# A change to a kernel

A Trainium2 kernel in Tile. Each change is traced through the code before it is run; then its result is given, and at the end why.

## The inputs

From the reference program:

~~~python
D_MODEL = 1024
BATCH = 1
SEQ = 1024
DEPTH = 1
CHUNK = 128
GM_GROUPS = 8
GM_WIDTH = 512
GM_GROUP_DIM = GM_WIDTH // GM_GROUPS
N_HEADS = 8
N_KV_HEADS = 2
HEAD_DIM = 64
Q_PER_KV = N_HEADS // N_KV_HEADS
Q_WIDTH = N_HEADS * HEAD_DIM
KV_WIDTH = N_KV_HEADS * HEAD_DIM
WINDOW = 128
BLOCK = 128
N_BRANCH = 2
D_FF = ((-(-8 * D_MODEL // 3) + 255) // 256) * 256
IN_WIDTH = 2 * GM_WIDTH + Q_WIDTH + 2 * KV_WIDTH + N_BRANCH * D_MODEL
N_MOD = 6
EPS = 1e-6
NEG_INF = -1e30
kernel_name = "hybrid_gmlp_swa_alibi_adaln_encoder"
_drawn_inputs = setup_inputs
def setup_inputs(seed: int = 0) -> dict:
    key = jax.random.key(seed)
    ks = jax.random.split(key, 20)
    f32 = jnp.float32
    def nrm(k, shape, scale):
        return jax.random.normal(k, shape, f32) * scale
    def gain(k, shape):
        return 1.0 + 0.02 * jax.random.normal(k, shape, f32)
    L, D = DEPTH, D_MODEL
    return {
        "x": nrm(ks[0], (BATCH, SEQ, D), 1.0),
        "c": nrm(ks[1], (BATCH, D), 1.0),
        "w_ada": nrm(ks[2], (L, D, N_MOD * D), 0.5 * D ** -0.5),
        "b_ada": nrm(ks[3], (L, N_MOD * D), 0.02),
        "norm1_g": gain(ks[4], (L, D)),
        "w_in": nrm(ks[5], (L, D, IN_WIDTH), D ** -0.5),
        "gm_v_g": gain(ks[6], (L, GM_WIDTH)),
        "gm_w_s": nrm(ks[7], (L, GM_GROUPS, CHUNK, CHUNK), CHUNK ** -0.5),
        "gm_b_s": gain(ks[8], (L, GM_GROUPS, CHUNK)),
        "q_norm_g": gain(ks[9], (L, HEAD_DIM)),
        "k_norm_g": gain(ks[10], (L, HEAD_DIM)),
        "attn_sink": nrm(ks[11], (L, N_HEADS), 0.5),
        "w_a": nrm(ks[12], (L, GM_WIDTH, D), GM_WIDTH ** -0.5),
        "w_b": nrm(ks[13], (L, Q_WIDTH, D), Q_WIDTH ** -0.5),
        "w_o": nrm(ks[14], (L, D, D), D ** -0.5),
        "norm2_g": gain(ks[15], (L, D)),
        "w_ffn_in": nrm(ks[16], (L, D, 2 * D_FF), D ** -0.5),
        "w_ffn_out": nrm(ks[17], (L, D_FF, D), D_FF ** -0.5),
    }
def setup_inputs(seed=0):
    import zlib
    import numpy as np
    out = dict(_drawn_inputs(seed))
    spreads = {}
    factors = {'b_ada': 2.792,
     'norm1_g': 8.0,
     'gm_v_g': 8.0,
     'gm_b_s': 8.0,
     'q_norm_g': 8.0,
     'k_norm_g': 8.0,
     'attn_sink': 8.0,
     'norm2_g': 8.0}
    for name, (base, spread) in spreads.items():
        noise = np.random.default_rng([zlib.crc32(name.encode()), seed]).standard_normal(out[name].shape)
        drawn = base * np.exp(spread * noise) if base else spread * noise
        out[name] = __import__('jax').numpy.asarray(drawn.astype(out[name].dtype))
    for name, factor in factors.items():
        out[name] = (out[name] * factor).astype(out[name].dtype)
    return out
~~~

## The kernel

This version passes the check below. Parts that the changes do not touch are left out, as marked.

~~~python
from contextlib import ExitStack
import concourse.bass as bass
import concourse.tile as tile
from concourse import mybir
from concourse.masks import make_identity
from concourse._compat import with_exitstack
F32 = mybir.dt.float32
F32R = mybir.dt.float32r
BF16 = mybir.dt.bfloat16
AF = mybir.ActivationFunctionType
ALU = mybir.AluOpType
AX = mybir.AxisListType
PSUM = bass.MemoryType.PSUM
P = 128
D = 1024
S = 1024
KT = D // P
HALF = 512
NT = HALF // P
NB = S // P
GW = 512
GROUPS = 8
HD = 64
NH = 8
# ... lines 25 to 28 left out
EPS = 1e-6
NEG = -1e30
UNIT = 1024
FA, FB, FC = 2, 1, 4
# ... lines 33 to 56 left out
):
# ... lines 58 to 70 left out
    V, A, G, T = (Engine(e) for e in (nc.vector, nc.scalar, nc.gpsimd, nc.tensor))
    pool = lambda name, bufs=1, **kw: tc.tile_pool(name=name, bufs=bufs, **kw)
    const = ctx.enter_context(pool("const"))
    wpool = ctx.enter_context(pool("wpool", 3))
    mid = ctx.enter_context(pool("mid", 12))
    t2 = ctx.enter_context(pool("t2", 4))
# ... lines 77 to 82 left out
    def nm(s):
        n_names[0] += 1
        return f"{s}_{n_names[0]}"
    def mm_bank():
        return psum.tile([P, 512], F32, tag="mm", name=nm("mm"))
    def at_bank():
        return psum.tile([P, 512], F32, tag="at", name=nm("at"))
    def tmp(dt=F32):
        return t2.tile([P, 512], dt, tag="t2", name=nm("t2"))
    def stream(tag):
        return t2.tile([P, 512], F32, tag=tag, name=nm(tag), bufs=2)
    def midt(dt, shape):
        return mid.tile([P, 2048], dt, tag="mid", name=nm("mid")).rearrange(
            "p (a b) -> p a b", a=shape
        )
# ... lines 98 to 100 left out
    def jt(dt, shape):
# ... lines 102 to 104 left out
    def sm(n, name):
        return small.tile([P, n], F32, tag=name, name=nm(name))
    def load(dst, src):
        tc.keep_in_program_order(nc.sync.dma_start(dst, src))
    def store(dst, src):
        nc.gpsimd.dma_start(dst, src)
    def astore(dst, src):
        ins = nc.scalar.dma_start(dst, src)
        if in_order[0]:
            tc.keep_in_program_order(ins)
    def after(ins, prev):
        if prev is not None:
            tc.add_manual_dep(
                ins.ins, prev.ins.name,
                mybir.DependencyInfo(mybir.DependencyClass.NoSync, mybir.DependencyReason.DATA),
                reason="issue order")
        return ins
    def raw_unit(src):
        if callable(src):
            return src()
        r = wpool.tile([P, UNIT], F32, tag="raw", name=nm("raw"))
        load(r, src)
        return r
    def unit(src, eng=None, raw=None):
        r = raw if raw is not None else raw_unit(src)
        if isinstance(r, tuple):
            r, sums = r
            sums()
        h = wpool.tile([P, UNIT], F32R, tag="wh", name=nm("wh"))
        l = wpool.tile([P, UNIT], F32R, tag="wl", name=nm("wl"))
        A.copy(h, r)
        (eng or V).tensor_tensor(l, r, h.bitcast(F32), op=ALU.subtract)
        return h, l
    def mm3(out, a, b, first, last):
        T.matmul(out, a[0], b[0], start=first, stop=False)
        T.matmul(out, a[0], b[1], start=False, stop=False)
        T.matmul(out, a[1], b[0], start=False, stop=last)
    ident = const.tile([P, P], F32, tag="ident", name="ident")
# ... lines 143 to 148 left out
    V.tensor_scalar(zeros, ones, 0.0, None, op0=ALU.mult)
    nhalf = const.tile([P, 16], F32, tag="nhalf", name="nhalf")
# ... lines 151 to 154 left out
    bada, g1c, g2c, bsT = cc[:, :48], cc[:, 48:56], cc[:, 56:64], cc[:, 64:72]
    badap = const.tile([P, 48], F32, tag="badap", name="badap")
    def load_cond():
        crow = wpool.tile([P, UNIT], F32, tag="raw", name="crow")[0:1, :]
# ... lines 159 to 172 left out
    def ada_dot(r, col):
        V.scalar_tensor_tensor(
            out=r, in0=r, scalar=1.0, in1=silu_c, op0=ALU.mult, op1=ALU.mult,
            accum_out=acc_mod[:, col : col + 1],
# ... lines 177 to 187 left out
    def ada_pair(k):
        r = midt(F32, 2)
        load(r.rearrange("p a b -> p (a b)"), w_ada1[k])
        return r
    x1d = dram.tile([D, S], F32, tag="x1d", name="x1d")
    NP = NF // 2
    wS = dram.tile([NP, P, 4 * HALF], F32, tag="wS", name="wS")
    tA = dram.tile([NP, P, 4 * HALF], F32, tag="tA", name="tA")
    tB = dram.tile([NP, P, 4 * HALF], F32, tag="tB", name="tB")
# ... lines 197 to 206 stand in the diff
    attp = apool_ctx.enter_context(pool("attp", 6))
    silu_c = cpool.tile([P, D], F32, tag="c", name="silu_c")
    rows = apool.tile([P, GW + 2 * HD + NH], F32, tag="rows", name="rows")
    vgain, gq, gk = rows[:, :GW], rows[:, GW : GW + HD], rows[:, GW + HD : GW + 2 * HD]
    sinkb = rows[:, GW + 2 * HD :]
    gqk = apool.tile([P, HD], F32, tag="gqk", name="gqk")
    nsink = apool.tile([P, NH], F32, tag="nsink", name="nsink")
    bias = apool.tile([P, NH, 384], BF16, tag="bias", name="bias")
    def attention_constants():
        load(rows, rowv.partition_broadcast(P))
        tc.keep_in_program_order(V.scalar_tensor_tensor(
            out=gqk, in0=gq, scalar=HD ** -0.5, in1=gk, op0=ALU.mult, op1=ALU.mult))
        V.tensor_scalar(nsink, sinkb, -1.0, None, op0=ALU.mult)
    def bias_base():
        d0, d1 = tmp()[:, :384], tmp()[:, :384]
        G.iota(d0, pattern=[[1, 384]], base=-P, channel_multiplier=-1,
               allow_small_or_imprecise_dtypes=True)
        V.tensor_scalar(d1, d0, -1.0, None, op0=ALU.mult)
        V.tensor_tensor(d0, d0, d1, op=ALU.max)
        V.tensor_scalar(d1, d0, float(P), NEG, op0=ALU.is_gt, op1=ALU.mult)
# ... lines 227 to 235 left out
        T.matmul(bank, zero, one.unsqueeze(1).to_broadcast([P, 4, P]), start=True, stop=False)
# ... lines 237 to 240 left out
    def col_rstd(ss, n, r):
        pt = at_bank()
# ... lines 243 to 263 left out
        V.scalar_tensor_tensor(out=dst, in0=src, scalar=mod[:, sc + k : sc + k + 1], in1=rb,
                               op0=ALU.mult, op1=ALU.mult)
        A.activation(hH, dst, AF.Identity, bias=shift)
        V.scalar_tensor_tensor(out=hL, in0=dst, scalar=shift, in1=hH.bitcast(F32),
                               op0=ALU.add, op1=ALU.subtract)
    def split(src, dh, dl, eng=None):
        A.copy(dh, src)
        (eng or V).tensor_tensor(dl, src, dh.bitcast(F32), op=ALU.subtract)
# ... lines 272 to 300 left out
    def k_transpose(i, kds):
        n = len(kds)
        pt = at_bank()
# ... lines 304 to 307 left out
        src = pt[:, : NKV * n * P].rearrange("p (h t) -> p h t", h=NKV)
        cols = slice(i * P, (i + n) * P)
# ... lines 310 to 315 left out
        V.tensor_reduce(out=ms, in_=qq.rearrange("p (h d) -> p h d", d=HD), axis=AX.X, op=ALU.add)
# ... lines 317 to 322 left out
        V.tensor_tensor(q3, q3, r.unsqueeze(2).to_broadcast([P, NH, HD]), op=ALU.mult)
# ... lines 324 to 328 left out
            qhl = attp.tile([P, 512], F32R, tag="pt", name=nm("qhl"), bufs=6)
# ... lines 330 to 333 left out
    def q_transpose(qhls, qdst):
        for g, qhl in enumerate(qhls):
            pt = at_bank()
# ... lines 337 to 345 left out
    def scores(b, koff, kv, qs):
        lo, nsb, c0 = window(b, koff)
        n = nsb * P
        kc = slice(lo * P, lo * P + n)
# ... lines 350 to 363 left out
    def exps(lbs, nmx, es, kv):
        V.tensor_tensor(es, sinkb[:, kv * QPK : (kv + 1) * QPK], nmx, op=ALU.add)
        den = sm(QPK, "den")
        for j in range(QPK):
            act[0] = after(A.activation(lbs[j], lbs[j], AF.Exp, bias=nmx[:, j : j + 1], scale=-1.0,
                                        accum_out=den[:, j : j + 1]), act[0])
# ... lines 370 to 372 left out
        V.tensor_tensor(den, den, es, op=ALU.add)
# ... lines 374 to 376 left out
    def transposed(lbs):
        pts = []
        for c in range(0, lbs[0].shape[-1], P):
            pt = at_bank()
            for j in range(QPK):
                T.transpose(pt[:, j * P : (j + 1) * P], lbs[j][:, c : c + P], ident)
            pH = attp.tile([P, 512], F32R, tag="pt", name=nm("pH"), bufs=6)
            pL = attp.tile([P, 512], F32R, tag="pt", name=nm("pL"), bufs=6)
# ... lines 385 to 387 left out
    def values(b, koff, kv, pts, vts, i, oH, oL):
        lo = window(b, koff)[0]
        po = at_bank()
        for sb, pt in enumerate(pts):
# ... lines 392 to 400 left out
        cols = slice(i * P, (i + 1) * P)
        split(o.rearrange("p (j t) -> p j t", t=P), oH[rows, :, cols], oL[rows, :, cols], G)
    EARLY = 6
    Q = HALF
# ... lines 405 to 409 left out
        V.tensor_tensor(l, r, h.bitcast(F32), op=ALU.subtract)
# ... lines 411 to 417 left out
    sums = []
    spare = []
    outs = []
# ... lines 421 to 426 left out
    def ada_next(n):
        for _ in range(n):
            if ada_queue:
                col, gain = ada_queue.pop(0)
                ada_dot(raw_unit(w_ada2[col - GT1]), col)
                ada_end(col, gain)
    def ada_two():
# ... lines 434 to 436 left out
        r = jt(F32, 2)
        load(r, w_ada2[i : i + 2].rearrange("a p b -> p a b"))
        for a in range(2):
            col, gain = ada_queue.pop(0)
            ada_dot(r[:, a, :], col)
            ada_end(col, gain)
    def x_rows(hf, k):
        return xT[k * P : (k + 1) * P, hf * HALF : (hf + 1) * HALF]
    def flat(t):
# ... lines 446 to 455 stand in the diff
            next_x["ms"] = sm(8, "xms")
        t, c = i // 2, i % 2
        xk = stream("hs")
        load(xk, xr[t * P : (t + 1) * P, c * 512 : (c + 1) * 512])
        A.activation(xk, xk, AF.Square, accum_out=next_x["ms"][:, i : i + 1])
    def x_rstd():
        m = next_x["ms"].rearrange("p (t c) -> p t c", c=2)
        s = sm(4, "xs4")
        V.tensor_tensor(s, m[:, :, 0], m[:, :, 1], op=ALU.add)
        rstd(s, NT, rcol[1])
    shd = const.tile([P, 8], F32, tag="shd", name="shd")
    dsh, nsh = shd[:, :4], shd[:, 4:]
    blk = {}
    def lows(t, src):
        V.tensor_tensor(flat(t[1]), flat(src), flat(t[0]).bitcast(F32), op=ALU.subtract)
    def block_sums(k, hH, hL):
        if k == 0:
            for i, (name, src) in enumerate((("a0", x0d), ("a1", x0d), ("b0", x1sd), ("b1", x1sd))):
                blk[name] = midt(F32, 4)
                load(blk[name], src[i % 2 * 4 : i % 2 * 4 + 4].rearrange("a p b -> p a b"))
            blk["B22"] = (hH[1], hL[1])
            V.tensor_tensor(dsh, mod[:, SH1 + 4 : SH1 + 8], mod[:, SH1 : SH1 + 4], op=ALU.subtract)
            V.tensor_scalar(nsh, mod[:, SH1 + 4 : SH1 + 8], -1.0, None, op0=ALU.mult)
            return
        a0, a1, b0, b1 = (blk[x] for x in ("a0", "a1", "b0", "b1"))
        if k == 1:
            V.tensor_tensor(flat(b1), flat(b1), flat(b0), op=ALU.subtract)
        elif k < 4:
            if k == 2:
                blk["T3"] = (midt(F32R, 4), midt(F32R, 4))
            t = blk["T3"]
            for i in (0, 1) if k == 2 else (2, 3):
                A.activation(t[0][:, i, :], b1[:, i, :], AF.Identity, bias=dsh[:, i : i + 1])
                V.scalar_tensor_tensor(out=t[1][:, i, :], in0=b1[:, i, :], scalar=dsh[:, i : i + 1],
                                       in1=t[0][:, i, :].bitcast(F32), op0=ALU.add,
                                       op1=ALU.subtract)
        elif k == 4:
# ... lines 493 to 502 stand in the diff
            V.scalar_tensor_tensor(out=flat(b1), in0=flat(b1), scalar=-1.0, in1=flat(a0),
                                   op0=ALU.mult, op1=ALU.subtract)
            store(n2d[0], flat(b1))
    def half(hf):
        base = hf * NT
        koff = 0 if hf == 0 else NT - 1
        if hf == 0:
            in_order[0] = True
            xt = [midt(F32, 1) for _ in range(3)]
            xt = [xt[k // 3][:, 0, k % 3 * 640 : (k % 3 + 1) * 640] for k in range(KT)]
            hl4 = midt(F32R, 16)
            base_bias = bias_base()
            build_bias(*base_bias, range(7))
            A.activation(sm(QPK, "es"), ones[:, :QPK], AF.Silu)
            crow = load_cond()
            for k in range(KT):
                load(xt[k], xT[k * P : (k + 1) * P, :640])
            r = ada_pair(0)
            wq0, wk0 = raw_unit(w_q[0]), raw_unit(w_kv[0])
# ... lines 522 to 552 left out
            hH = [hid(), hid()]
            hL = [hid(), hid()]
        else:
            hH, hL = h_next
# ... lines 557 to 565 left out
        for k in range(KT):
# ... lines 567 to 607 left out
            q_parts = [(qps[t], sts[t], wq, oq, 512, True, True) for t in range(NT)]
            k_parts = [(kps[t], ksts[t], wk, ok, 256, hf == 1 or t == 4, hf == 1 or t % 2 or t == 4)
                   for t in range(nkv)]
            for group in ((q_parts, k_parts) if k == 4 else (q_parts + k_parts,)):
                for e in range(2):
                    for ps, st, w, o, n, first, last in group:
                        if e == 0:
                            T.matmul(ps, st[0], w[0][:, o : o + n], start=k == 0 and first, stop=False)
                            T.matmul(ps, st[0], w[1][:, o : o + n], start=False, stop=False)
                        else:
                            T.matmul(ps, st[1], w[0][:, o : o + n], start=False,
                                     stop=bool(k == KT - 1 and last))
            if k % 2 == 1 and k < KT - 1:
                wq = wq_next
        in_order[0] = False
        if hf == 0:
            attention_constants()
        vts = {}
        if hf == 1:
# ... lines 627 to 635 stand in the diff
            (V.tensor_copy if t % 2 else A.copy)(qraw[:, t, :], qps[t])
        kraw, banks = [], []
        for b in range(3):
            w = 512 if hf == 0 and b < 2 else 256
            r = attp.tile([P, 512], F32, tag="pt", name=nm("kraw"), bufs=6)
# ... lines 641 to 695 stand in the diff
        def next_raw():
            if srcs:
                ahead.append(raw_unit(srcs.pop(0)))
        def prepare(eng=G):
            if not ahead:
                next_raw()
            if ahead:
                units.append(unit(None, eng, ahead.pop(0)))
                next_raw()
        def begin_unit():
            if not ahead:
                next_raw()
            r = ahead.pop(0)
            if isinstance(r, tuple):
                r[1]()
                r = r[0]
            h, l = (wpool.tile([P, UNIT], F32R, tag=x, name=nm(x)) for x in ("wh", "wl"))
            A.copy(h, r)
            units.append((h, l))
            next_raw()
            return lambda: V.tensor_tensor(l, r, h.bitcast(F32), op=ALU.subtract)
        def prepare_due(eng=G):
# ... lines 718 to 750 stand in the diff
                if jobs:
                    jobs.pop(0)()
        if hf == 0:
            def x_spread():
                bc = spread(rcol[1], NT)
                next_x["rb"] = ss_tile()[:, :HALF]
                A.copy(next_x["rb"], bc)
            def x_mod(k):
                if k < KT:
                    if not h_next:
                        h_next.extend([[hid(), hid()], [hid(), hid()]])
                    next_x[k] = xk = stream("hs")
                    load(xk, x_rows(1, k))
                    V.scalar_tensor_tensor(out=xk, in0=xk, scalar=mod[:, SC1 + k : SC1 + k + 1],
                                           in1=next_x["rb"], op0=ALU.mult, op1=ALU.mult)
                if k:
                    x_low(k - 1)
                if k < KT:
                    A.activation(h_next[0][k // 4][:, k % 4, :], xk, AF.Identity,
                                 bias=mod[:, SH1 + k : SH1 + k + 1])
                    astore(x1sd[k], xk)
            def x_low(k):
                hi, lo = (t[k // 4][:, k % 4, :] for t in h_next)
# ... lines 774 to 785 stand in the diff
        if hf == 0:
            halo_v.update(vts)
# ... lines 788 to 795 stand in the diff
        qr += [q_norm(qraw[:, t, :]) for t in range(2, NT)]
        kdt = mid.tile([P, 2048], F32, tag="mid", name=nm("kd")).rearrange(
            "p (t h a d) -> p t h a d", h=NKV, a=2, d=HD)
        scale_k = lambda ts: [k_scale(kraw[t], kr[:, 2 * t : 2 * t + 2], kdt[:, t]) for t in ts]
        turn_k = lambda t, n: k_transpose(t + 2 * hf, [kdt[:, i] for i in range(t, t + n)])
# ... lines 801 to 817 stand in the diff
        work = [(i, kv) for i in range(NT) for kv in range(NKV)]
        nw = len(work)
        for t in range(NT):
            if t == NT - 1:
# ... lines 822 to 824 left out
            if t < NT - 1:
                q0 = q_split(qraw[:, t + 1, :])
                if t < NT - 2:
                    q_mult(qraw[:, t + 2, :], qr[t + 2])
# ... lines 829 to 863 stand in the diff
                prepare_due()
                sc = q_step(s)
                pts = transposed(st)
                den = exps(*sc, work[s][1])
            run_jobs(1)
            fill(FA)
            normalise(sc[0], sc[2], den)
            prepare_due()
# ... lines 872 to 899 stand in the diff
    apool_ctx.close()
    jpools.append(ffn_ctx.enter_context(pool("j", 6, reuse_waits="tile")))
# ... lines 902 to 982 stand in the diff
        b, r = raw_unit(w_gb[d]), raw_unit(w_ga[d])
        load(flat(g), gd[d])
        s1, s2, s4 = b[:, :Q], r[:, :Q], r[:, Q:]
        added(s1, b[:, Q:])
        added(s2, s1)
        added(s4, s2)
# ... lines 989 to 996 stand in the diff
    def gate_step(d, i):
        if d >= KT:
            return
        u, part, t, dst, scale = GSTEP[i]
        if i == 0:
            gbank[d] = mm_bank()
        w = gunits[d][u]
        for k in range(4):
            ks = slice(part * Q + k * P, part * Q + (k + 1) * P)
            for j, (p, q) in enumerate(((0, 0), (0, 1), (1, 0))):
                T.matmul(gbank[d], w[p][:, ks], t[q][:, k, :], start=i + k + j == 0,
                         stop=k == 3 and j == 2, skip_group_check=True)
# ... lines 1009 to 1033 stand in the diff
        t = branch[br, hf]
        for k in range(4):
            kc = slice(br * Q + k * P, br * Q + (k + 1) * P)
            mm3(pb, (wab[0][:, kc], wab[1][:, kc]), (t[0][:, k, :], t[1][:, k, :]), k == 0, k == 3)
        return pb
    def project_out(d, br, hf, pb):
        s = gates[d][:, 2 * hf + br, :]
        V.scalar_tensor_tensor(out=s, in0=s, scalar=1.0, in1=pb, op0=ALU.add, op1=ALU.mult)
    def project(d, wab, br, hf):
        project_out(d, br, hf, project_mm(d, wab, br, hf))
    def merge(d, hf):
# ... lines 1045 to 1050 left out
        if d < 6:
            store(md[hf][d], o)
    def load_m(q, hf):
        mf[q, hf] = midt(F32, 4)
        n = 4 - 2 * q
        load(mf[q, hf][:, :n], md[hf][4 * q : 4 * q + n].rearrange("a p b -> p a b"))
    wabs = {0: unit(w_ab[0])}
    ots = []
    def o_loads(j):
        ots[:] = [stream(x) for x in ("hs", "hs", "xs", "xs")]
        for t, i in zip(ots, (2, 3, 0, 1)):
            load(t, w_o[i][:, j * Q : (j + 1) * Q])
    def o_sums(j):
        x0, x1, y0, y1 = ots
        added(x1, x0)
        added(x0, y0)
        added(y0, x1)
        added(y1, y0)
        for t, n in ((x1, 1), (x0, 3), (y0, 2), (y1, 4)):
# ... lines 1070 to 1093 stand in the diff
        if d:
            gate_step(d, 2)
        gate_step(d + 1, 0)
        if d:
            project(d, wab, 1, 0)
# ... lines 1099 to 1102 left out
        if d + 2 < KT:
            gate_prep(d + 2)
        if d:
            project(d, wab, 0, 0)
        if d < KT - 1:
            wabs[d + 1] = unit(w_ab[d + 1])
# ... lines 1109 to 1116 left out
        for hf in range(2):
# ... lines 1118 to 1125 left out
        if d == 6:
            wu = ounits(w_o[0])
    assert not ada_queue
    def oprod(us, t, banks, first, ks=range(4)):
        for k in ks:
            w, o = us[k // 2], (k % 2) * 512
            for d in range(4):
                ds = slice(o + d * P, o + (d + 1) * P)
# ... lines 1134 to 1145 left out
        V.tensor_tensor(flat(out), flat(a), flat(b), op=op)
# ... lines 1147 to 1156 left out
        V.scalar_tensor_tensor(out=out, in0=src, scalar=col, in1=out, op0=ALU.mult, op1=ALU.add)
    def ssq(x, first, ss, eng=V):
# ... lines 1159 to 1171 left out
    wu = ounits(w_o[1])
# ... lines 1173 to 1177 left out
    V.scalar_tensor_tensor(out=flat(m11), in0=flat(m22), scalar=-1.0, in1=flat(m12),
                           op0=ALU.mult, op1=ALU.subtract)
# ... lines 1180 to 1182 left out
    wu = ounits(wos[2][0])
# ... lines 1184 to 1194 left out
    V.scalar_tensor_tensor(out=flat(m21), in0=flat(m11), scalar=-1.0, in1=flat(m21),
                           op0=ALU.mult, op1=ALU.subtract)
    wu = ounits(wos[3][0])
# ... lines 1198 to 1202 left out
    wu = ounits(w_o[3])
# ... lines 1204 to 1208 left out
    wu = ounits(wos[1][0])
# ... lines 1210 to 1225 left out
    wu = ounits(wos[4][0])
# ... lines 1227 to 1264 left out
        V.tensor_tensor(l, src, h.bitcast(F32), op=ALU.subtract)
# ... lines 1266 to 1278 left out
        r = wpool.tile([P, UNIT], F32, tag="raw", name=nm("raw"))
# ... lines 1280 to 1309 left out
    STEPS = ((0, 0, "B11", "a", True), (0, 1, "B21", "b", True), (1, 0, "T2", "a", False),
# ... lines 1311 to 1314 left out
    def product(f, i):
        u, part, t, b, first = STEPS[i]
# ... lines 1317 to 1321 left out
        for k in range(4):
            ks = slice(part * Q + k * P, part * Q + (k + 1) * P)
            h, l = w[0][:, ks], w[1][:, ks]
            x, y = t[0][:, k, :], t[1][:, k, :]
            for j, (p, q) in enumerate(((h, x), (h, y), (l, x))):
                T.matmul(o, p, q, start=first and k + j == 0, stop=k == 3 and j == 2,
                         skip_group_check=True)
    def plain_row(f):
        o = banks[f, "x"] = at_bank()
        w = U[f, 3]
        for part, t in enumerate((B11, B21)):
            for k in range(4):
                ks = slice(part * Q + k * P, part * Q + (k + 1) * P)
# ... lines 1335 to 1374 left out
    later = []
    def run_later(n):
        for _ in range(n):
# ... lines 1378 to 1405 left out
        V.tensor_tensor(out, a, b, op=ALU.add)
# ... lines 1407 to 1412 left out
        V.scalar_tensor_tensor(out=x[:, k, :], in0=x[:, k, :], scalar=mod[:, SC2 + col : SC2 + col + 1],
                               in1=rb, op0=ALU.mult, op1=ALU.mult)
# ... lines 1415 to 1420 left out
        V.scalar_tensor_tensor(out=X0[:, k, :], in0=X1[:, k, :], scalar=SHA(k + 4),
                               in1=X0[:, k, :], op0=ALU.add, op1=ALU.add)
# ... lines 1423 to 1425 left out
        V.scalar_tensor_tensor(out=m, in0=X0[:, k, :], scalar=SHA(k + 4 * q), in1=m,
                               op0=ALU.subtract, op1=ALU.subtract)
# ... lines 1428 to 1430 left out
        V.scalar_tensor_tensor(out=t[1][:, k, :], in0=X1[:, k, :], scalar=SHA(k + 4),
                               in1=t[0][:, k, :].bitcast(F32), op0=ALU.add, op1=ALU.subtract)
# ... lines 1433 to 1464 left out
        for _ in range(n):
# ... lines 1466 to 1471 left out
    parts = [(fu, p) for fu in order for p in range(2)]
# ... lines 1473 to 1481 left out
    def blk(x, i):
        return lambda e: x[e][:, i * Q : (i + 1) * Q]
    OUT = (
# ... lines 1485 to 1501 left out
                r = wpool.tile([P, UNIT], F32, tag="raw", name=nm("raw"))
# ... lines 1503 to 1513 left out
    with tc.manual_schedule():
        U[4, 0], U[5, 0], U[0, 0], U[1, 0] = early
        buf = mid.tile([P, 2048], F32, tag="mid", name=nm("ws"))
        ws, ups = buf[:, :UNIT], (buf[:, UNIT:], cpool.tile([P, UNIT], F32, tag="c", name="ru"))
# ... lines 1518 to 1597 left out
        c1, e7, e4 = (midt(F32, 4) for _ in range(3))
# ... lines 1599 to 1644 left out
        def step_mm(n, d):
            i, e = work[n]
            _, _, b, first = OUT[i]
            w = ready[n]
            ds, ts = slice(d * P, (d + 1) * P), slice(Q, 2 * Q)
# ... lines 1650 to 1653 left out
        for n, (i, e) in enumerate(work):
            _, _, b, first = OUT[i]
# ... lines 1656 to 1735 left out
~~~

## The check

Each version is built for the chip and then run in the instruction-level simulator with its race detector on. The run must end, and the outputs must be finite and agree with the reference within bounds. A version can fail by a data race, a semaphore race, a deadlock, NaN or inf, wrong values, a read of memory that it has not written, or a refusal by the build. The simulator fills memory that was never written with NaN and refuses most reads of bytes that still belong to an earlier tile. Tile gives a tile its slot at its first write; tiles of one tag take their slots in the order in which the code first writes them, while other ready work may be reordered; a deadlock over slots is found when the kernel is built. The race detector takes semaphore waits and drains, with what follows from them, as order. Queue order serves between TensorE's matmuls and transposes, except in the row-tile case below; on another engine it does not order a compute instruction's write after an earlier compute instruction's read, whatever the distance. It also counts as data races, when nothing orders them, two engines on one PSUM bank and 32-partition quadrant, reads included; two matmuls from different row tiles of one tiling mode into one bank and quadrant; and two Pool instructions in which different Q7 cores both read or both write the same 16 partitions, the cores being counted from each operand's start partition. A wait on an engine's compute instruction covers its earlier compute instructions. Most reads of SBUF or PSUM bytes last written under another tensor's name are refused, padding included.

## Change 1, to the kernel above

~~~diff
--- before.py
+++ after.py
@@ -197,10 +197,9 @@
     rows_d = lambda n, name, dt=F32, w=HALF: dram.tile([n, P, w], dt, tag=name, name=name)
     x0d, x1sd = rows_d(KT, "x0d"), rows_d(KT, "x1sd")
     n2d, t1d, o0d = rows_d(1, "n2d", w=2048), rows_d(1, "t1d", w=2048), rows_d(2, "o0d", F32R, 2048)
-    uvd = rows_d(4, "uvd", w=2048)
+    t4d, g0d = rows_d(1, "t4d", w=2048), rows_d(2, "g0d", F32R, 2048)
     gd = rows_d(KT, "gd", w=2048)
     wos = [None] + [rows_d(1, f"wos{i}", w=2048) for i in range(1, 5)]
-    usd = [rows_d(2, f"usd{i}", w=UNIT) for i in range(2)]
     md = [rows_d(KT, f"md{h}") for h in range(2)]
     apool_ctx = ExitStack()
     apool = apool_ctx.enter_context(pool("apool"))
@@ -446,10 +445,6 @@
         return t.rearrange("p a b -> p (a b)")
     def added(dst, src):
         V.tensor_tensor(dst, dst, src, op=ALU.add)
-    def column_sum(j):
-        r = raw_unit(w_v[j])
-        x = raw_unit(w_u[j])
-        return r, lambda: added(r, x)
     next_x = {}
     def x_square(i):
         if i == 0:
@@ -493,10 +488,8 @@
             V.tensor_tensor(flat(a1), flat(a0), flat(a1), op=ALU.subtract)
         elif k == 5:
             V.tensor_tensor(flat(a1), flat(a1), flat(b1), op=ALU.add)
-            t = blk["T4"] = (midt(F32R, 4), midt(F32R, 4))
-            A.copy(flat(t[0]), flat(a1))
+            store(t4d[0], flat(a1))
         elif k == 6:
-            lows(blk["T4"], a1)
             V.tensor_tensor(flat(b0), flat(a0), flat(b0), op=ALU.subtract)
             store(t1d[0], flat(b0))
         else:
@@ -627,9 +620,7 @@
             G.tensor_copy(kbuf[:, :, :, 0 : 2 * P], kbuf[:, :, :, 3 * P : 5 * P].bitcast(F32))
             vts[0], vts[1] = halo_v[3], halo_v[4]
         qs = [midt(F32R, 16), midt(F32R, 16)]
-        bsrc = [w_u[k] for k in range(4)] if hf == 0 else [
-            lambda: column_sum(0), lambda: column_sum(1), w_v[2], w_v[3]]
-        bridge = [unit(bsrc[0], V)]
+        wvs = [unit(w_v[0], V)]
         in_order[0] = True
         qraw = midt(F32, 4)
         for t in range(NT):
@@ -641,55 +632,34 @@
             (V.tensor_copy if b % 2 else A.copy)(r[:, :w], kbk[b][:, :w])
             banks.append((r, w))
             kraw += [r[:, i : i + 256] for i in range(0, w, 256)]
+        hs_ = [(hH[k // 4][:, k % 4], hL[k // 4][:, k % 4]) for k in range(KT)]
         if hf == 0:
-            mv = [(hH[k // 4][:, k % 4], hL[k // 4][:, k % 4]) for k in range(KT)]
+            mv = hs_
         else:
-            mv = [tuple(x[:, k % 4] for x in blk["T3" if k < 4 else "T4"]) for k in range(KT)]
-        def bridge_copy(i):
-            u = midt(F32, 4)
-            if hf:
-                load(flat(u), uvd[0])
-                for t in range(NT):
-                    V.tensor_tensor(u[:, t, :], vps[t], u[:, t, :], op=ALU.add)
-            else:
-                for t in range(NT):
-                    A.copy(u[:, t, :], vps[t])
-            store(uvd[2 * hf + i], flat(u))
-        def bridge_product(k):
-            wv = bridge[k // 2]
+            mv = [tuple(x[:, k] for x in blk["T3"]) for k in range(4)]
+        def v_product(k):
+            wv = wvs[k // 2]
             o = (k % 2) * 512
             for t in range(NT):
                 cols = slice(t * P, (t + 1) * P)
-                for j, (p, q) in enumerate(((0, 0), (0, 1), (1, 0))):
-                    T.matmul(vps[t], mv[k][p][:, cols], wv[q][:, o : o + 512],
-                             start=k + j == 0, stop=k in (3, KT - 1) and j == 2,
-                             skip_group_check=True)
-            if k == 3:
-                bridge_copy(0)
-        def gate_sum(d):
+                mm3(vps[t], (hs_[k][0][:, cols], hs_[k][1][:, cols]),
+                    (wv[0][:, o : o + 512], wv[1][:, o : o + 512]), k == 0, k == KT - 1)
+        def halves_raw(w, i, cols):
             r = wpool.tile([P, UNIT], F32, tag="raw", name=nm("raw"))
-            load(r, w_gb[d])
-            x = stream("hs")
-            load(x, w_ga[d][:, :Q])
-            return r, lambda: added(r[:, :Q], x)
-        def uv_sum(j):
-            r, x = raw_unit(w_v[j]), raw_unit(w_v[2 + j])
-            ys = [stream("hs") for _ in range(2)]
-            for i, y in enumerate(ys):
-                load(y, w_u[j][:, i * Q : (i + 1) * Q])
-            def sums():
-                added(r, x)
-                store(usd[0][j], r)
-                for i, y in enumerate(ys):
-                    c = slice(i * Q, (i + 1) * Q)
-                    V.tensor_tensor(x[:, c], r[:, c], y, op=ALU.add)
-                store(usd[1][j], x)
-            return x, sums
+            load(r.rearrange("p (a b) -> p a b", a=2),
+                 w[2 * i : 2 * i + 2, :, cols].rearrange("a p b -> p a b"))
+            return r
+        def pair_raw(i):
+            r, x = (halves_raw(w, i, slice(0, Q)) for w in (w_gb, w_ga))
+            return r, lambda: added(r, x)
+        srcs = [w_u[k] for k in range(4)]
         if hf == 0:
-            srcs = [w_ga[d] for d in range(KT)] + [w_q[0], w_kv[0]]
+            srcs += [w_ga[d] for d in range(4)] + [w_s] + [w_ga[d] for d in range(4, KT)]
+            srcs += [w_q[0], w_kv[0]]
         else:
-            srcs = [lambda d=d: gate_sum(d) for d in range(KT)]
-            srcs += [lambda j=j: uv_sum(j) for j in range(2)]
+            srcs += [lambda i=i: pair_raw(i) for i in range(4)] + [w_s]
+            srcs += [lambda i=i: halves_raw(w_gb, i, slice(Q, 2 * Q)) for i in range(4)]
+        ups = []
         units = []
         ahead = []
         due = [0]
@@ -718,33 +688,59 @@
             for _ in range(due[0]):
                 prepare(eng)
             due[0] = 0
+        def u_filler(k, ts):
+            wu = units[k // 2]
+            if not ups:
+                ups.extend(mm_bank() for _ in range(NT))
+            o = (k % 2) * 512
+            for t in ts:
+                cols = slice(t * P, (t + 1) * P)
+                mm3(ups[t], (hs_[k][0][:, cols], hs_[k][1][:, cols]),
+                    (wu[0][:, o : o + 512], wu[1][:, o : o + 512]), k == 0, k == KT - 1)
+            if k == KT - 1:
+                for t in ts:
+                    (V.tensor_copy if t % 2 else A.copy)(ut[:, t, :], ups[t])
+            if k % 2 and ts[-1] == NT - 1:
+                due[0] += 1
         gbanks = {}
         def gate_filler(d, ks):
-            if ks[0] == 0:
-                gbanks[d] = mm_bank()
-            wg = units[d]
+            if hf == 0:
+                wg, o, dst, end = units[4 + d + (d > 3)], 0, 2 - ks[0] // 4 * 2, KT - 1
+                key, first, ts = d, 0, mv
+            else:
+                p = ks[0] // 4
+                wg, o, dst, end = units[4 + d // 2 + 5 * p], d % 2 * Q - 4 * p * P, 3 - 2 * p, 3 + 4 * p
+                key, first, ts = (d, p), 4 * p, mv if p == 0 else blk["T4m"]
+            if ks[0] == first:
+                gbanks[key] = mm_bank()
             for k in ks:
-                kc = slice(k * P, (k + 1) * P)
+                kc = slice(o + k * P, o + (k + 1) * P)
                 for j, (p, q) in enumerate(((0, 0), (0, 1), (1, 0))):
-                    T.matmul(gbanks[d], wg[p][:, kc], mv[k][q], start=k + j == 0,
+                    T.matmul(gbanks[key], wg[p][:, kc], ts[k][q], start=k == first and j == 0,
                              stop=k in (3, KT - 1) and j == 2, skip_group_check=True)
             if ks[-1] in (3, KT - 1):
-                c = tmp()
-                A.copy(c, gbanks[d])
-                i = ks[-1] // 4
-                j = ((2, 0), (3, 1))[hf][i]
-                astore(gd[d][:, j * Q : (j + 1) * Q], c)
-            if ks[-1] == KT - 1:
-                due[0] += 1
-        parts = [(0, 0)]
-        for d in range(1, KT):
-            parts += [(d, 0), (d - 1, 1)]
-        parts.append((KT - 1, 1))
-        fillers = [(d, (4 * p + k, 4 * p + k + 1)) for d, p in parts for k in (0, 2)]
+                c = stream("hs")
+                A.copy(c, gbanks[key])
+                astore(gd[d][:, dst * Q : (dst + 1) * Q], c)
+                if ks[-1] == end and (hf == 0 or d % 2):
+                    due[0] += 1
+        fillers = [(u_filler, k, (t, t + 1)) for k in range(KT) for t in (0, 2)]
+        later = []
+        if hf == 0:
+            for ds, out in ((range(4), fillers), (range(4, KT), later)):
+                parts = [(ds[0], 0)]
+                for d in ds[1:]:
+                    parts += [(d, 0), (d - 1, 1)]
+                parts.append((ds[-1], 1))
+                out += [(gate_filler, d, (4 * p + k, 4 * p + k + 1)) for d, p in parts for k in (0, 2)]
+        else:
+            for p, out in enumerate((fillers, later)):
+                out += [(gate_filler, d, (4 * p + k, 4 * p + k + 1)) for d in range(KT) for k in (0, 2)]
         def fill(n):
             for _ in range(n):
                 if fillers:
-                    gate_filler(*fillers.pop(0))
+                    f = fillers.pop(0)
+                    f[0](*f[1:])
         jobs = []
         def run_jobs(n):
             for _ in range(n):
@@ -774,12 +770,12 @@
                 V.scalar_tensor_tensor(out=lo, in0=next_x[k], scalar=mod[:, SH1 + k : SH1 + k + 1],
                                        in1=hi.bitcast(F32), op0=ALU.add, op1=ALU.subtract)
         vps = [mm_bank() for _ in range(NT)]
-        bridge.append(unit(bsrc[1], V))
+        wvs.append(unit(w_v[1], V))
         kr = kv_norms(banks, nkv)
         if hf == 0:
             x_square(2)
             x_square(3)
-        bridge_product(0)
+        v_product(0)
         qr = [q_norm(qraw[:, t, :]) for t in range(2)]
         for t in range(nkv):
             vts[t + 2 * hf] = v_tile(kraw[t][:, P : 2 * P])
@@ -788,8 +784,8 @@
         if hf == 0:
             x_square(4)
             x_square(5)
-        bridge_product(1)
-        bridge.append(unit(bsrc[2], V))
+        v_product(1)
+        wvs.append(unit(w_v[2], V))
         if hf == 0:
             x_square(6)
             x_square(7)
@@ -801,17 +797,20 @@
         scale_k((0, 1))
         if hf == 0:
             x_rstd()
-        bridge_product(2)
+        v_product(2)
         q_mult(qraw[:, 0, :], qr[0])
-        bridge_product(3)
+        v_product(3)
         q0 = q_split(qraw[:, 0, :])
         turn_k(0, 2)
         scale_k(range(2, nkv))
-        bridge.append(unit(bsrc[3], V))
+        wvs.append(unit(w_v[3], V))
         q_mult(qraw[:, 1, :], qr[1])
         if hf == 0:
             x_spread()
-        bridge_product(4)
+        v_product(4)
+        ut = midt(F32, NT)
+        oH = midt(F32R, 4)
+        oL = midt(F32R, 4)
         def q_step(s):
             i, kv = work[s]
             return scores(base + i, koff, kv, qs[i // 2][:, (i % 2) * 8 : (i % 2) * 8 + 8, :])
@@ -829,35 +828,38 @@
                 if t == NT - 2:
                     A.activation(sm(QPK, "es"), ones[:, :QPK], AF.Exp)
                     sc = q_step(0)
-                bridge_product(5 + t)
+                v_product(5 + t)
             if t == 0:
                 for i in range(2, nkv, 2):
                     turn_k(i, min(2, nkv - i))
             if t < 2:
                 prepare(V)
-        bridge_copy(1)
-        oH = midt(F32R, 4)
-        oL = midt(F32R, 4)
-        if hf == 0:
-            jobs.extend(lambda k=k: x_mod(k) for k in range(KT + 1))
-        else:
-            def n2_load():
-                blk["n2f"] = midt(F32, 4)
-                load(flat(blk["n2f"]), n2d[0])
-            def n2_part(i):
-                if i == 0:
-                    blk["n2"] = (midt(F32R, 4), midt(F32R, 4))
-                f, t = blk["n2f"], blk["n2"]
-                if i:
-                    V.scalar_tensor_tensor(out=t[1][:, i - 1, :], in0=f[:, i - 1, :],
-                                           scalar=nsh[:, i - 1 : i],
-                                           in1=t[0][:, i - 1, :].bitcast(F32), op0=ALU.add,
-                                           op1=ALU.subtract)
-                if i < 4:
-                    A.activation(t[0][:, i, :], f[:, i, :], AF.Identity, bias=nsh[:, i : i + 1])
-            jobs.extend([lambda: None] * 3)
-            jobs.append(n2_load)
-            jobs.extend(lambda i=i: n2_part(i) for i in range(5))
+        vgs = [tmp() for _ in range(NT)]
+        vr = sm(NT, "vr")
+        for t in range(NT):
+            V.tensor_copy(vgs[t], vps[t])
+        def n2_part(i):
+            if i == 0:
+                blk["n2"] = (midt(F32R, 4), midt(F32R, 4))
+            f, t = blk["n2f"], blk["n2"]
+            if i:
+                V.scalar_tensor_tensor(out=t[1][:, i - 1, :], in0=f[:, i - 1, :],
+                                       scalar=nsh[:, i - 1 : i],
+                                       in1=t[0][:, i - 1, :].bitcast(F32), op0=ALU.add,
+                                       op1=ALU.subtract)
+            if i < 4:
+                A.activation(t[0][:, i, :], f[:, i, :], AF.Identity, bias=nsh[:, i : i + 1])
+        def load_f(name, src):
+            blk[name] = midt(F32, 4)
+            load(flat(blk[name]), src[0])
+        def t4_high():
+            blk["T4"] = (midt(F32R, 4), midt(F32R, 4))
+            A.copy(flat(blk["T4"][0]), flat(blk["t4f"]))
+            blk["T4m"] = {4 + k: tuple(x[:, k] for x in blk["T4"]) for k in range(4)}
+        if hf:
+            jobs.extend([lambda: None] * 6)
+            jobs.append(lambda: load_f("t4f", t4d))
+            jobs.append(t4_high)
         pts = None
         for s in range(nw):
             if s:
@@ -872,28 +874,92 @@
             if s == 0:
                 end_unit()
             st = sc[0]
+            if s == nw - 1:
+                for vg in vgs:
+                    act[0] = after(A.activation(vg, vg, AF.Gelu_apprx_tanh), act[0])
+                for t, vg in enumerate(vgs[:3]):
+                    V.tensor_tensor_reduce(
+                        out=stream("hs"), in0=vg, in1=vg, op0=ALU.mult, op1=ALU.add,
+                        scale=1.0, scalar=0.0, accum_out=vr[:, t : t + 1])
             if s:
                 i, kv = work[s - 1]
                 values(base + i, koff, kv, pts, vts, i, oH, oL)
+            if s == nw - 1:
+                A.activation(stream("hs"), vgs[3], AF.Square, accum_out=vr[:, 3:])
+                for vg in vgs[:2]:
+                    V.tensor_tensor(vg, vg, vgain, op=ALU.mult)
+                V.tensor_scalar(vr, vr, 1.0 / GW, EPS, op0=ALU.mult, op1=ALU.add)
+                G.tensor_tensor(vr, vr, nhalf[:, :NT], op=ALU.pow)
             fill(FB)
         prepare_due(V)
         pts = transposed(st)
-        run_jobs(99)
-        fill(2)
+        fill(FC)
         prepare_due(V)
-        fill(FC - 2)
+        if hf:
+            lows(blk["T4"], blk["t4f"])
+        vH, vL = midt(F32R, GROUPS), midt(F32R, GROUPS)
+        for vg in vgs[2:]:
+            V.tensor_tensor(vg, vg, vgain, op=ALU.mult)
+        for t, vg in enumerate(vgs):
+            cs = slice(t * HD, (t + 1) * HD)
+            v3 = vg.rearrange("p (g d) -> p g d", d=HD)
+            A.activation(vH[:, :, cs], v3, AF.Identity, scale=vr[:, t : t + 1])
+            V.scalar_tensor_tensor(
+                out=vL[:, :, cs], in0=v3, scalar=vr[:, t : t + 1], in1=vH[:, :, cs].bitcast(F32),
+                op0=ALU.mult, op1=ALU.subtract)
+        for t in range(NT):
+            act[0] = after(A.activation(ut[:, t, :], ut[:, t, :], AF.Gelu_apprx_tanh), act[0])
         i, kv = work[-1]
         values(base + i, koff, kv, pts, vts, i, oH, oL)
-        fill(2)
+        fill(99)
         prepare_due(V)
-        fill(99)
+        ws = units[8]
+        gH = midt(F32R, 4)
+        gL = midt(F32R, 4)
+        def mix(gp):
+            pg = at_bank()
+            for e in range(2):
+                g = 2 * gp + e
+                wc = slice(g * P, (g + 1) * P)
+                mm3(pg[:, e * 256 : (e + 1) * 256], (ws[0][:, wc], ws[1][:, wc]),
+                    (vH[:, g, :], vL[:, g, :]), True, True)
+            for e in range(2):
+                g = 2 * gp + e
+                uu = ut[:, :, g * HD : (g + 1) * HD]
+                V.scalar_tensor_tensor(
+                    out=uu, in0=pg[:, e * 256 : (e + 1) * 256].rearrange("p (n d) -> p n d", d=HD),
+                    scalar=bsT[:, g : g + 1], in1=uu, op0=ALU.add, op1=ALU.mult,
+                )
+        def turn_g(ct):
+            pt = at_bank()
+            for t in range(NT):
+                T.transpose(pt[:, t * P : (t + 1) * P], ut[:, t, ct * P : (ct + 1) * P], ident)
+            split(pt, gH[:, ct, :], gL[:, ct, :])
+        fillers.extend(later)
+        if hf == 0:
+            jobs.extend(lambda k=k: x_mod(k) for k in range(KT + 1))
+        else:
+            load_f("n2f", n2d)
+            jobs.extend(lambda i=i: n2_part(i) for i in range(5))
+        for i in range(8):
+            fill(2)
+            run_jobs(1)
+            prepare_due(V)
+            if i < 4:
+                mix(i)
+                if i == 3:
+                    due[0] += 1
+            else:
+                turn_g(i - 4)
+        run_jobs(99)
         if hf == 0:
             early.extend(units[-2:])
             store(o0d[0], flat(oH))
             store(o0d[1], flat(oL))
+            store(g0d[0], flat(gH))
+            store(g0d[1], flat(gL))
         else:
-            outs.extend((oH, oL))
-            spare.extend(units[-2:])
+            outs.extend((oH, oL, gH, gL))
         in_order[0] = False
     half(0)
     half(1)
@@ -902,81 +968,7 @@
     B22, N2 = blk["B22"], blk["n2"]
     T1J = (jt(F32R, 4), jt(F32R, 4))
     t1f = jt(F32, 4)
-    uv_raw = [raw_unit(usd[0][0])]
     load(flat(t1f), t1d[0])
-    uv = []
-    def load_uv(i):
-        uv.append(midt(F32, 4))
-        load(flat(uv[-1]), uvd[i])
-    load_uv(3)
-    load_uv(0)
-    uv_raw.append(raw_unit(usd[0][1]))
-    vgain_b = stream("hs")
-    load(vgain_b, rowv[:GW].partition_broadcast(P))
-    uv_raw.append(raw_unit(usd[1][0]))
-    load_uv(2)
-    load_uv(1)
-    c2, up1, c1, u0 = uv
-    A.copy(flat(T1J[0]), flat(t1f))
-    lows(T1J, t1f)
-    ubank = [mm_bank() for _ in range(NT)]
-    def uv_product(us, t, first):
-        for k in range(4):
-            w, o = us[k // 2], (k % 2) * 512
-            for i in range(NT):
-                cols = slice(i * P, (i + 1) * P)
-                for j, (p, q) in enumerate(((0, 0), (0, 1), (1, 0))):
-                    T.matmul(ubank[i], t[p][:, k, cols], w[q][:, o : o + 512],
-                             start=first and k + j == 0, stop=k == 3 and j == 2,
-                             skip_group_check=True)
-    def uv_out(dst, scale):
-        for i in range(NT):
-            V.tensor_tensor(dst[:, i, :], ubank[i], dst[:, i, :], op=ALU.add)
-        for i in range(NT):
-            A.activation(dst[:, i, :], dst[:, i, :], AF.Gelu_apprx_tanh, scale=scale)
-    vhl = {}
-    def v_chain(hf, v):
-        vr = sm(NT, "vr")
-        for i in range(NT):
-            A.activation(tmp(), v[:, i, :], AF.Square, accum_out=vr[:, i : i + 1])
-        V.tensor_scalar(vr, vr, 1.0 / GW, EPS, op0=ALU.mult, op1=ALU.add)
-        G.tensor_tensor(vr, vr, nhalf[:, :NT], op=ALU.pow)
-        for i in range(NT):
-            V.tensor_tensor(v[:, i, :], v[:, i, :], vgain_b, op=ALU.mult)
-        alloc = jt if hf else midt
-        vH, vL = alloc(F32R, GROUPS), alloc(F32R, GROUPS)
-        vhl[hf] = vH, vL
-        for i in range(NT):
-            cs = slice(i * HD, (i + 1) * HD)
-            v3 = v[:, i, :].rearrange("p (g d) -> p g d", d=HD)
-            A.activation(vH[:, :, cs], v3, AF.Identity, scale=vr[:, i : i + 1])
-            V.scalar_tensor_tensor(
-                out=vL[:, :, cs], in0=v3, scalar=vr[:, i : i + 1], in1=vH[:, :, cs].bitcast(F32),
-                op0=ALU.mult, op1=ALU.subtract)
-    def mix(hf, u):
-        vH, vL = vhl[hf]
-        for gp in range(GROUPS // 2):
-            pg = at_bank()
-            for e in range(2):
-                g = 2 * gp + e
-                wc = slice(g * P, (g + 1) * P)
-                mm3(pg[:, e * 256 : (e + 1) * 256], (ws_u[0][:, wc], ws_u[1][:, wc]),
-                    (vH[:, g, :], vL[:, g, :]), True, True)
-            for e in range(2):
-                g = 2 * gp + e
-                uu = u[:, :, g * HD : (g + 1) * HD]
-                V.scalar_tensor_tensor(
-                    out=uu, in0=pg[:, e * 256 : (e + 1) * 256].rearrange("p (n d) -> p n d", d=HD),
-                    scalar=bsT[:, g : g + 1], in1=uu, op0=ALU.add, op1=ALU.mult,
-                )
-    gs = {}
-    def turn_g(hf, u):
-        gH, gL = gs[hf] = midt(F32R, 4), midt(F32R, 4)
-        for ct in range(4):
-            pt = at_bank()
-            for t in range(NT):
-                T.transpose(pt[:, t * P : (t + 1) * P], u[:, t, ct * P : (ct + 1) * P], ident)
-            split(pt, gH[:, ct, :], gL[:, ct, :])
     gates, gunits, gbank = {}, {}, {}
     def gate_prep(d):
         g = gates[d] = jt(F32, 4)
@@ -989,8 +981,8 @@
         u = unit(None, V, r)
         h, l = tmp(F32R), tmp(F32R)
         split(s1, h, l)
-        V.tensor_tensor(g[:, 1::2, :], g[:, 1::2, :], g[:, 2:3, :].to_broadcast([P, 2, Q]),
-                        op=ALU.add)
+        added(g[:, 3, :], g[:, 2, :])
+        added(g[:, 1, :], g[:, 3, :])
         gunits[d] = u, (h, l)
         A.activation(g[:, 0, :], g[:, 0, :], AF.Tanh, scale=0.5)
     GSTEP = ((0, 0, N2, 1, -0.5), (1, 0, T1J, 3, -0.5), (0, 1, B22, 2, 0.5))
@@ -1009,25 +1001,14 @@
         o = gates[d][:, dst, :]
         V.tensor_tensor(o, gbank[d], o, op=ALU.add)
         A.activation(o, o, AF.Tanh, scale=scale)
-    uv_product(spare, N2, True)
-    uv_out(c2, -1.0)
-    ws = [unit(None, V, r) for r in uv_raw[:2]]
-    uv_product(ws, T1J, False)
-    uv_raw.append(raw_unit(usd[1][1]))
-    def last_sum(j):
-        x = raw_unit(w_u[2 + j])
-        return unit(None, V, (uv_raw[2 + j], lambda: added(uv_raw[2 + j], x)))
-    ws = [last_sum(j) for j in range(2)]
-    v_chain(0, c2)
-    for i in range(NT):
-        A.activation(u0[:, i, :], u0[:, i, :], AF.Gelu_apprx_tanh)
-    uv_out(c1, -1.0)
-    gate_prep(0)
-    uv_product(ws, B22, False)
-    ws_u = unit(w_s, V)
-    uv_out(up1, 1.0)
-    v_chain(1, c1)
-    branch = {(1, 1): outs}
+    def branch_load(src):
+        t = (midt(F32R, 4), midt(F32R, 4))
+        for i in range(2):
+            nc.gpsimd.dma_start(flat(t[i]), src[i])
+        return t
+    branch = {(1, 1): outs[:2], (0, 1): outs[2:]}
+    branch[1, 0] = branch_load(o0d)
+    branch[0, 0] = branch_load(g0d)
     mf = {}
     def project_mm(d, wab, br, hf):
         pb = at_bank()
@@ -1070,24 +1051,16 @@
             store(wos[n][0][:, j * Q : (j + 1) * Q], t)
     def ounits(src):
         return [unit(src[:, j * UNIT : (j + 1) * UNIT], V) for j in range(2)]
+    gate_prep(0)
+    A.copy(flat(T1J[0]), flat(t1f))
+    lows(T1J, t1f)
+    pb = project_mm(0, wabs[0], 1, 1)
     gate_step(0, 0)
-    mix(0, u0)
+    gate_prep(1)
     gate_step(0, 1)
-    pbs = {}
-    pbs[1] = project_mm(0, wabs[0], 1, 1)
     gate_step(0, 2)
-    turn_g(0, u0)
-    gate_prep(1)
-    branch[0, 0] = gs[0]
-    o0 = (midt(F32R, 4), midt(F32R, 4))
-    for i in range(2):
-        nc.gpsimd.dma_start(flat(o0[i]), o0d[i])
-    branch[1, 0] = o0
-    project_out(0, 1, 1, pbs[1])
-    mix(1, up1)
+    project_out(0, 1, 1, pb)
     project(0, wabs[0], 1, 0)
-    turn_g(1, up1)
-    branch[0, 1] = gs[1]
     ada_two()
     for d in range(KT):
         wab = wabs[d]
~~~

### Trace

1. The diff in order.
- Scratch: `uvd` and `usd` go; `t4d` [1,P,2048] F32 and `g0d` [2,P,2048] F32R come. `column_sum` goes.
- `block_sums`: k==5 stores `a1` to `t4d`; k==6 drops the T4 low.
- Half, weights: `bridge` becomes `wvs` over `w_v`; `srcs` is rebuilt; `u_filler` and a new `gate_filler` appear; c moves from tag t2 to hs.
- Half, middle: `v_product`, `ut`, `oH`, `oL`; `vgs` takes four t2 tiles; jobs load T4.
- Last attention step: gelu, `tensor_tensor_reduce`, `vH`/`vL`. Final loop of 8: `later` gate fillers, `mix`, `turn_g`, x_mod or n2 jobs.
- After the halves: the uv algebra is removed, `gate_prep` sums change, `branch_load` is added.

2. Unit indices, hf 0. `srcs` gives w_u 0-3, w_ga[0..3] 4-7, w_s 8, w_ga[4..7] 9-12, w_q 13, w_kv 14. `units[4 + d + (d > 3)]` gives 4, 7, 9 and 12 for d = 0, 3, 4 and 7. `ws = units[8]` is w_s and `units[-2:]` is 13 and 14. In hf 1, pairs are 4-7, w_s is 8, second halves 9-12; `4 + d // 2 + 5 * p` gives 4, 7, 9, 12. With p=1, d=1, k=4 the start is 512 - 512 + 512 = 512, the second half of a two-d unit. Correct.

3. Can the three wh/wl slots deadlock? Two units come from `prepare(V)`; `end_unit` at s==0 implies one from `begin_unit` in an omitted line. Each finished unit adds one. After the 32 fillers 8 are consumed, so 0..10 exist and 8, 9, 10 are held. Final loop, hf 0: i=0 is (4,0) on unit 9; i=1 is (5,0) on 10; i=2 is (4,1), which frees 9, and unit 11 is made; i=3 is (6,0) on 11, with the last `mix` freeing 8 and adding one due; i=4 is (5,1), freeing 10, and 12 and 13 are made; i=5 is (7,0) on 12; i=6 frees 11, and 14 is made; i=7 is (7,1). At most three are live. Hf 1: unit 9 ends at i=1, 10 at i=3, 11 at i=5, 12 at i=7, also at most three with 8. It closes.

4. Does `fill(99)` use an unprepared unit? Visible fills are 8·3 + 4 = 28 at least. The last four in hf 0 are (2,1) and (3,1) on units 6 and 7, already made. In hf 1 they are d = 6 and 7, p=0, on unit 7.

5. Gate arithmetic. Formerly the hf 1 bank ran over k=0..7, copied T3 at k=3 and T3+T4 at k=7, and both had g2 added. Now `key` is (d,p), `start=k == first and j == 0` clears at k=0 or k=4, and slots 3 and 1 hold T3 and T4 alone. `added(g[:, 3, :], g[:, 2, :])` then `added(g[:, 1, :], g[:, 3, :])` give T3+g2 and T4+T3+g2, as before. `pair_raw` sums the first halves of w_gb and w_ga; `halves_raw` takes the second half of w_gb, as `gate_sum` did. Hf 0 slots are 2 and 0, as before. All four parts of gd[d] are written before `load(flat(g), gd[d])`.

6. T4 availability. `run_jobs(1)` stands outside `if s:`, so it runs for s=0..7. Six empty jobs, then the load at s=6 and `t4_high` at s=7. `lows(blk["T4"], blk["t4f"])` follows. p=1 fillers sit in `later` only, after both parts. `store(t4d[0], flat(a1))` comes after a1's final addition, and k==6 does not alter a1.

7. Mid tag, 12 slots; `hid` is left out, so the harder case counts its four tiles here. Hf 0, final loop: hH/hL 4, ut, oH, oL, vH, vL make 9; next-half high and low make 11 by i=1. At i=4 vH and vL are dead, the second high, gH and gL make 12. At i=5 `fill(2)` emits (7,0), the last read of hH[0] and hL[0], before `x_mod(5)` first writes the second low: 11. Is that order real? `fill(2)` precedes `run_jobs(1)`, so it is.

8. Mid tag, hf 1. The peak in attention is hH/hL 4, T3 2, qs 2, oH, oL = 10. By s=6 the u fillers are done, leaving B22 2, T3 2, one qs, ut, oH, oL = 8; t4f and T4 high make 10. After `lows`, t4f dies and T4 is 2; vH, vL give 11. Once T3 is dead, n2f and n2 reach 12. At i=4 vH and vL are gone and n2f ends in `n2_part(4)` before gH and gL: 11. Afterwards B22 2, N2 2, outs 4 and two branch loads 4 are exactly 12.

9. The t2 tag has 4 slots, all held by `vgs` from the v copies to vL. `gate_filler` now uses `stream("hs")`, so no visible `tmp()` lies between. `normalise` and parts of `values` are left out; a `tmp()` there would deadlock, but nothing printed shows one.

10. The hs tag has 2 slots. After `x_mod(k)` only xk(k) is live; c takes the other and is released by its `astore`; `x_mod(k+1)` then takes that slot, and `x_low(k)` frees the first. No cycle. Raw has 3 slots: one pair ahead is two tiles, and `prepare` consumes it before `next_raw`.

11. PSUM. `vps` is copied to `vgs` before the s loop, so `ups` can take those mm banks; `ut` copies end before the gate banks. Tile orders readers against TensorE by bank.

12. Values. `v_product` and `u_filler` contract all eight k with `hs_`, which replaces the block algebra. The squares read vg after gelu and before `vgain`; column 3 comes from ScalarE. `vr` is complete before the `pow`, by tile dependencies. Is `tensor_tensor_reduce` legal? Both inputs are F32 SBUF tiles with all 128 partitions, starting in one quadrant; the accumulator is a [P,1] column. The Trainium skill does not name that builder, which leaves a small risk.

13. Post-half. T1J 2, t1f and gates 0 and 1 are 5 of the 6 j slots; two `gate_prep` calls take 4 t2 tiles, free by then; wabs[0], u0 and u1 take 3 wh slots. `project_out(0, 1, 1, pb)` reads gate slot 3 after `gate_step(0, 1)`; `project(0, wabs[0], 1, 0)` reads slot 2 after step 2. `g0d` and `o0d` are written in half 0 and read under their own names. No printed line uses `uvd`, `usd` or `ws_u` any longer.

14. No printed line yields a fault. The riskiest new access is the first write of the second low tile at i=5, closed by `fill(2)` ahead of `run_jobs(1)`. What remains is t2 use in omitted lines and the reduce builder. The version is expected to pass.

Verdict before the run: it passes the check (chance of passing: 77 in 100).

### Result

The version passed the check.

## Why change 1 passed

A near version deadlocked:

~~~text
DeadlockException: Deadlock detected!
Tile hs_670_3256 (needed by I-3257, InstTensorCopy from kernel.py::66) is waiting for a slot of tag 'hs' of pool 't2' (bufs=2); all of that tag's slots are held by hs_666_3234, hs_667_3236.
Tile raw_743_3533 (needed by I-3534, InstDMACopy from kernel.py::108) is waiting for a slot of tag 'raw' of pool 'wpool' (bufs=3); all of that tag's slots are held by raw_665_3232, raw_696_3345, raw_730_3477.
If the tiles on a line above must be live at the same time, raise bufs= for their tag or give some of them another tag.
  line 1711, in kernel: with _tile.TileContext(nc) as tc:
~~~

From that version to this one:

~~~diff
--- before.py
+++ after.py
@@ -645,19 +645,12 @@
                 mm3(vps[t], (hs_[k][0][:, cols], hs_[k][1][:, cols]),
                     (wv[0][:, o : o + 512], wv[1][:, o : o + 512]), k == 0, k == KT - 1)
-        def pair_raw(i):
+        def halves_raw(w, i, cols):
             r = wpool.tile([P, UNIT], F32, tag="raw", name=nm("raw"))
             load(r.rearrange("p (a b) -> p a b", a=2),
-                 w_gb[2 * i : 2 * i + 2, :, :Q].rearrange("a p b -> p a b"))
-            xs = []
-            for a in range(2):
-                x = stream("hs")
-                load(x, w_ga[2 * i + a][:, :Q])
-                xs.append(x)
-            return r, lambda: [added(r[:, a * Q : (a + 1) * Q], xs[a]) for a in range(2)]
-        def second_raw(i):
-            r = wpool.tile([P, UNIT], F32, tag="raw", name=nm("raw"))
-            load(r.rearrange("p (a b) -> p a b", a=2),
-                 w_gb[2 * i : 2 * i + 2, :, Q:].rearrange("a p b -> p a b"))
+                 w[2 * i : 2 * i + 2, :, cols].rearrange("a p b -> p a b"))
             return r
+        def pair_raw(i):
+            r, x = (halves_raw(w, i, slice(0, Q)) for w in (w_gb, w_ga))
+            return r, lambda: added(r, x)
         srcs = [w_u[k] for k in range(4)]
         if hf == 0:
@@ -666,5 +659,5 @@
         else:
             srcs += [lambda i=i: pair_raw(i) for i in range(4)] + [w_s]
-            srcs += [lambda i=i: second_raw(i) for i in range(4)]
+            srcs += [lambda i=i: halves_raw(w_gb, i, slice(Q, 2 * Q)) for i in range(4)]
         ups = []
         units = []
@@ -954,7 +947,7 @@
             prepare_due(V)
             if i < 4:
-                if i == 0:
+                mix(i)
+                if i == 3:
                     due[0] += 1
-                mix(i)
             else:
                 turn_g(i - 4)
~~~

The tightest place is the prefetch in half 1 against the two `hs` slots. After the 16 u fillers, units 0 to 6 exist and the fourth pair (unit 7) is ahead. Its sum runs only when unit 4 is finished, at filler (1,0). Before that, filler (0,0) needs `c = stream("hs")`.

The near version loaded `w_ga` into `x = stream("hs")` twice per pair, so a waiting pair held both slots. The message fits: `raw_665`, `hs_666` and `hs_667` carry consecutive numbers, as one `pair_raw` call gives them. An InstTensorCopy needing `hs_670` waits for those two. It is likely `A.copy(c, gbanks[key])`; the message does not name it. The sums that would free the slots stand later in the code, and `in_order[0]` is set; the printed lines show its effect only in `astore`, so that it also keeps the sums from moving ahead is inferred. The later raw loads had filled their tag too, so `raw_743` also waits.

The passing version takes both tiles from `raw`: `r, x = (halves_raw(w, i, slice(0, Q)) for w in (w_gb, w_ga))`. A waiting pair holds two of three raw slots and no `hs` slot. `prepare` sums and splits it before the following `next_raw()`. The diff also moves the `due[0] += 1` for `w_s` from `i == 0` to `i == 3`, after the last `mix`; that concerns the `wh` and `wl` slots, which the message does not list. The deciding rule, slots taken at first write in code order per tag, comes from the check's text. That both orders close is shown by the pass.

On a chip. No chip run of this version is shown, and a pass in the simulator leaves that open.

The trace in hindsight. The forecast was right. Step 10 comes nearest: its raw count, "one pair ahead is two tiles", holds. But its `hs` count covers only `x_mod` in half 0, and never tests why the pair in half 1 must stay off `hs`.
Step 13 is false: "`project(0, wabs[0], 1, 0)` reads slot 2 after step 2". With `2 * hf + br` the slot is 1, which `gate_step(0, 0)` writes; the order still holds.
Recounted and right: units 0 to 14, 28 visible fills, the mid peaks of 12.
Step 3's `begin_unit`, step 9's t2 count and step 12's reduce rested on left-out lines or a guess; the pass settles all three for the checker.

To carry over. When a change prefetches operands several units ahead, count for each tag the slots a waiting prefetch holds, and check that the tiles of that tag first written in the code before the instruction that releases them fit in the slots left over.
